# A change to a kernel

A Trainium2 kernel in Tile for eight cores. Each change is traced through the code before it is run; then its result is given, and at the end why.

## The inputs

From the reference program:

~~~python
D_MODEL = 1024
BATCH = 1
SEQ = 512
DEPTH = 1
NORM_EPS = 1e-6
D_FF = 2816
ATTN_HEAD_DIM = 64
ATTN_HEADS_PER_GROUP = 4
ATTN_GROUPS = ((128, 1), (512, 4), (2048, 16))
N_ATTN_GROUPS = 3
ATTN_WIDTH = N_ATTN_GROUPS * ATTN_HEADS_PER_GROUP * ATTN_HEAD_DIM
ATTN_OUT_WIDTH = ATTN_HEADS_PER_GROUP * ATTN_HEAD_DIM
ROPE_THETA = 500000.0
ROPE_DIM = ATTN_HEAD_DIM // 4
RWKV_HEAD_DIM = 64
RWKV_WIDTH = D_MODEL
RWKV_HEADS = RWKV_WIDTH // RWKV_HEAD_DIM
DECAY_LORA = 64
ICLR_LORA = 64
GATE_LORA = 160
RWKV_GN_EPS = 64e-5
RWKV_STREAM = 3 * RWKV_WIDTH + DECAY_LORA + ICLR_LORA + GATE_LORA
IN_COLS = 3 * ATTN_WIDTH + RWKV_STREAM + 2 * D_MODEL
kernel_name = 'hybrid_dilated_attn_rwkv7_macaron'
_drawn_inputs = setup_float32
def setup_float32(seed: int = 0) -> dict:
    key = jax.random.key(0)
    ks = iter(jax.random.split(key, 40))
    f32 = jnp.float32
    def nrm(shape, scale):
        return jax.random.normal(next(ks), shape, f32) * scale
    def gain(shape):
        return 1.0 + 0.05 * jax.random.normal(next(ks), shape, f32)
    L, D, F = DEPTH, D_MODEL, D_FF
    RW, H, N = RWKV_WIDTH, RWKV_HEADS, RWKV_HEAD_DIM
    return {
        'x': nrm((BATCH, SEQ, D), 1.0),
        'ffn1_norm': gain((L, D)),
        'ffn1_w_gate': nrm((L, D, F), D ** -0.5),
        'ffn1_w_up': nrm((L, D, F), D ** -0.5),
        'ffn1_w_down': nrm((L, F, D), F ** -0.5),
        'mix_norm': gain((L, D)),
        'w_in': nrm((L, D, IN_COLS), D ** -0.5),
        'gate_bias': nrm((L, 2 * D), 0.1),
        'attn_w_up': nrm((L, ATTN_OUT_WIDTH, D), ATTN_OUT_WIDTH ** -0.5),
        'rwkv_mu': jax.random.uniform(next(ks), (L, RWKV_STREAM), f32),
        'rwkv_w0': jax.random.uniform(next(ks), (L, RW), f32, -6.0, -1.0),
        'rwkv_w2': nrm((L, DECAY_LORA, RW), 0.1 * DECAY_LORA ** -0.5),
        'rwkv_a0': nrm((L, RW), 0.1),
        'rwkv_a2': nrm((L, ICLR_LORA, RW), 0.1 * ICLR_LORA ** -0.5),
        'rwkv_g2': nrm((L, GATE_LORA, RW), GATE_LORA ** -0.5),
        'rwkv_k_k': 0.85 + 0.05 * jax.random.normal(next(ks), (L, RW), f32),
        'rwkv_k_a': gain((L, RW)),
        'rwkv_r_k': nrm((L, H, N), 0.1),
        'rwkv_ln_w': gain((L, RW)),
        'rwkv_ln_b': nrm((L, RW), 0.02),
        'rwkv_w_out': nrm((L, RW, D), RW ** -0.5),
        'w_o': nrm((L, D, D), D ** -0.5),
        'ffn2_norm': gain((L, D)),
        'ffn2_w_gate': nrm((L, D, F), D ** -0.5),
        'ffn2_w_up': nrm((L, D, F), D ** -0.5),
        'ffn2_w_down': nrm((L, F, D), F ** -0.5),
        'final_norm': gain((D,)),
    }
def setup_float32(seed=0):
    import zlib
    import numpy as np
    out = dict(_drawn_inputs(seed))
    spreads = {}
    factors = {'gate_bias': 4.987,
     'rwkv_w2': 8.0,
     'rwkv_a0': 4.375,
     'rwkv_a2': 4.751,
     'rwkv_k_k': 4.424,
     'rwkv_k_a': 3.643,
     'rwkv_ln_w': 4.351,
     'rwkv_ln_b': 8.0,
     'ffn2_norm': 2.961}
    for name, (base, spread) in spreads.items():
        noise = np.random.default_rng([zlib.crc32(name.encode()), seed]).standard_normal(out[name].shape)
        drawn = base * np.exp(spread * noise) if base else spread * noise
        out[name] = jnp.asarray(drawn.astype(out[name].dtype))
    for name, factor in factors.items():
        out[name] = (out[name] * factor).astype(out[name].dtype)
    return out
def setup_inputs():
    return {k: jnp.asarray(v).astype(jnp.bfloat16) for k, v in setup_float32(0).items()}
~~~

## The kernel

This version passes the check below. Parts that the changes do not touch are left out, as marked.

~~~python
import numpy as np
import concourse.bass as bass
from concourse import mybir
FP = mybir.dt.float32
BF = mybir.dt.bfloat16
AF = mybir.ActivationFunctionType
OP = mybir.AluOpType
ALL = ("core_a", "core_b", "hbm")
GROUPS = [list(range(8))]
DBG_NAMES = []
DBG = False
S, D, F = 512, 1024, 2816
FC = F // 8
EPS = 1e-6
GN_EPS = 64e-5
EXPM05 = float(np.exp(-0.5))
PIECES = ((0, 128), (128, 128), (256, 96))
C_R, C_K, C_V, C_L, C_G = 2304, 3328, 4352, 5376, 5664
def input_shard_spec():
    col3 = (None, None, ALL)
    row2 = (None, ALL)
    return {
        "ffn1_w_gate": col3, "ffn1_w_up": col3, "ffn1_w_down": col3,
        "ffn2_w_gate": col3, "ffn2_w_up": col3, "ffn2_w_down": col3,
        "attn_w_up": col3, "rwkv_w2": col3, "rwkv_a2": col3, "rwkv_g2": col3,
        "rwkv_w_out": col3, "w_o": col3,
        "rwkv_w0": row2, "rwkv_a0": row2, "rwkv_k_k": row2, "rwkv_k_a": row2,
        "rwkv_ln_w": row2, "rwkv_ln_b": row2, "mix_norm": row2, "ffn2_norm": row2,
        "rwkv_r_k": (None, ALL, None), "final_norm": (ALL,),
    }
def _bf16(a):
    import ml_dtypes
    return np.ascontiguousarray(a).astype(ml_dtypes.bfloat16)
def _constants():
# ... lines 35 to 51 left out
    P, J = pl[:, None], i64[None, :]
# ... lines 53 to 68 left out
    def rope(pos):
        ang = pos[None, :].astype(np.float64) * inv[:, None]
        c = np.ones((64, len(pos)))
        s = np.zeros((64, len(pos)))
        c[0:8] = c[8:16] = np.cos(ang)
        s[0:8] = s[8:16] = np.sin(ang)
        return np.concatenate([c, c], 0), np.concatenate([s, s], 0)
# ... lines 76 to 94 left out
def kernel(tc, ins, outs):
    nc = tc.nc
    V, A, T, G, SP = nc.vector, nc.scalar, nc.tensor, nc.gpsimd, nc.sync
# ... lines 98 to 101 left out
    HS = (slice(0, 64), slice(64, 128))
    PAT = "R p f -> S p R f"
    LNEXP = "natural_log_exp_and_others"
    def dbg(name, ap):
        if DBG:
            t = nc.dram_tensor("dbg_" + name, list(ap.shape), ap.dtype)
            DBG_NAMES.append("dbg_" + name)
            SP.dma_start(out=t[tuple(slice(None) for _ in ap.shape)], in_=ap)
    ET = mybir.EngineType
    def after(inst, *others, sync=False):
        cls = mybir.DependencyClass.Sync if sync else mybir.DependencyClass.NoSync
        for o in others:
            tc.add_manual_dep(inst.ins, o.ins.name, mybir.DependencyInfo(cls, mybir.DependencyReason.SCHED_ONLY), reason="order")
        return inst
    from contextlib import ExitStack
    with ExitStack() as es:
        sb = es.enter_context(tc.sbuf_pool(name="sb", bufs=1))
        wk = es.enter_context(tc.sbuf_pool(name="wk", bufs=2))
        ps = es.enter_context(tc.psum_pool(name="ps", bufs=1))
        pcur = [sb]
        def st(shape, dt, name, tag=None, pool=None):
            return (pool or pcur[0]).tile(shape, dt, name=name, tag=tag or name)
        def scope(name):
            return tc.sbuf_pool(name=name, bufs=1, reuse_waits="tile")
        def pj(shape=(128, 512), dt=FP):
            return ps.tile(list(shape), dt, name="pj", tag="pj", bufs=3)
        def pkk(shape=(128, 512), dt=FP):
            return ps.tile(list(shape), dt, name="pkk", tag="pkk", bufs=1)
        def ph(H, shape=(128, 512), dt=FP):
            return ps.tile(list(shape), dt, name=f"ph{H}", tag=f"ph{H}", bufs=2)
        pid = SP.partition_id()
        pidg = G.partition_id()
        half_sp = SP.snap(pid % 2)
        j_sp = SP.snap(pid // 2)
        half_t = T.snap(T.partition_id() % 2)
        half_g = G.snap(pidg % 2)
        p1 = scope("p1")
        p1p = p1.__enter__()
        xf = ins["x"].rearrange("b s d -> (b s) d")
        xn = st([128, 4, 1024], BF, "xn", pool=p1p)
        idb = st([128, 256], BF, "idb")
        A.dma_start(out=idb[:], in_=cid_d[:, :])
        ident = idb[:, 0:128]
        blk = idb[:, 128:256]
        grow = st([8, 128], BF, "grow", pool=p1p)
        A.dma_start(out=grow[:], in_=ins["ffn1_norm"][0].rearrange("(a b) -> a b", a=8))
        for t in range(4):
            SP.dma_start(out=xn[:, t, :], in_=xf[t * 128:(t + 1) * 128, :])
        wgu1 = st([128, 8, 2 * FC], BF, "wgu1", pool=p1p)
        SP.dma_start(out=wgu1[:, :, 0:FC], in_=ins["ffn1_w_gate"][0].rearrange("(k p) f -> p k f", p=128))
        SP.dma_start(out=wgu1[:, :, FC:2 * FC], in_=ins["ffn1_w_up"][0].rearrange("(k p) f -> p k f", p=128))
        xo = st([128, 4, 128], BF, "xo", pool=p1p)
        SP.dma_start(out=xo[:], in_=xf.rearrange("(n p) d -> p n d", p=128)[:, :, bass.ds(pid * 128, 128)])
        vrow = st([32, 128], BF, "vrow")
        vidx = {}
        G.memset(vrow[:], 0.0)
        def vload(names, ap, n=128):
            i = len(vidx)
            for q, nm in enumerate(names):
                vidx[nm] = i + q
            G.dma_start(out=vrow[i:i + len(names), 0:n], in_=ap)
        for nm in ("mix_norm", "rwkv_w0", "rwkv_a0", "rwkv_k_k", "rwkv_k_a", "rwkv_ln_w", "rwkv_ln_b", "ffn2_norm"):
            vload([nm], ins[nm][0:1, :])
        vload(["r_k"], ins["rwkv_r_k"].rearrange("a h n -> a (h n)"))
        mu3 = ins["rwkv_mu"][0, 0:3072].rearrange("(a b) -> a b", a=3)
        vload(["mu_r", "mu_k", "mu_v"], mu3[:, bass.ds(pidg * 128, 128)])
        vload(["gbA", "gbR"], ins["gate_bias"][0].rearrange("(a b) -> a b", a=2)[:, bass.ds(pidg * 128, 128)])
        vload(["mu_l0", "mu_l1"], ins["rwkv_mu"][0, 3072:3328].rearrange("(a b) -> a b", a=2))
        vload(["mu_l2"], ins["rwkv_mu"][0:1, 3328:3360], 32)
        def load_down(name, src, pool, deps=None):
            w = st([128, 3, 8, 128], BF, name, pool=pool)
            v = src.rearrange("(r f) d -> f r d", r=8)
            for i, (o, n) in enumerate(PIECES):
                d = SP.dma_start(out=w[0:n, i, :, :], in_=v[o:o + n, :, :])
                if deps:
                    after(d, *deps, sync=True)
            return w
        wd1 = load_down("wd1", ins["ffn1_w_down"][0], p1p)
        cm = st([128, main_np.shape[1]], BF, "cm")
        def K(name):
            o, n = offs[name]
            return cm[:, o:o + n]
        win = ins["w_in"][0].rearrange("(k p) c -> p k c", p=128)
        w_lora = st([128, 8, 288], BF, "w_lora")
        SP.dma_start(out=w_lora[:], in_=win[:, :, C_L:C_L + 288])
        w_rkv = st([128, 3, 8, 128], BF, "w_rkv")
        SP.dma_start(out=w_rkv[:, 0], in_=win[:, :, bass.ds(pid * 128 + C_K, 128)])
        def mm(out, lhsT, rhs, start=True, stop=True):
            return T.matmul(out, lhsT=lhsT, rhs=rhs, start=start, stop=stop)
        eps = st([128, 4], FP, "eps")
        for i, e in enumerate((EPS, GN_EPS, 4 * EPS, 10.0 * float(np.log(2.0)))):
            V.memset(eps[:, i:i + 1], e)
        def rsqrt(out, in_, ei, scale=1.0):
            a = A.activation(out, in_, AF.Ln, scale=scale, bias=eps[0:in_.shape[0], ei:ei + 1])
            b = A.activation(out, out, AF.Exp, scale=-0.5)
            return a, b
        def coll(bufs, sems):
            return tc.collective(replica_groups=GROUPS, shared_outs=bufs, sems=sems)
        def send(cc, sem, out, in_, pat=PAT):
            inc = cc.remote_dma_broadcast_einops(out, in_, remote_sem=sem, repeat=pat)
            cc.wait_inc(sem, inc, acquire=[out])
        mpe = tc.manual_schedule(engines={ET.PE})
        mpe.__enter__()
        A.preload_act_table_set(LNEXP)
        onesf = st([128, 128], BF, "onesf", pool=p1p)
        V.memset(onesf[:], 1.0)
        gcol = st([128, 8], FP, "gcol", pool=p1p)
        gp = ph(0, [128, 8], BF)
        T.transpose(gp[:], grow[:], ident[0:8, 0:8])
        V.tensor_copy(gcol[:], gp[:])
        h1 = st([128, 8, 512], BF, "h1", pool=p1p)
        ss1 = st([128, 4], FP, "ss1")
        rs1 = st([128, 4], FP, "rs1")
        for t in range(4):
            junk = wk.tile([128, 1024], BF, name="junk", tag="b2k", bufs=2)
            A.activation(junk[:], xn[:, t, :], AF.Square, accum_out=ss1[:, t:t + 1])
            tp = ph(t % 2, [128, 8, 128], BF)
            for k in range(8):
                T.transpose(tp[:, k, :], xn[:, t, k * 128:(k + 1) * 128], ident)
            V.tensor_tensor(h1[:, :, t * 128:(t + 1) * 128], tp[:], gcol[:].unsqueeze(2).broadcast_to([128, 8, 128]), OP.mult)
        rsqrt(rs1[:], ss1[:], 0, 1.0 / 1024)
        dg = st([128, 2, 4, 128], BF, "dg", pool=p1p)
        pr1 = ph(0)
        rsb1 = st([128, 512], FP, "rsb1", pool=p1p)
        for t in range(4):
            V.tensor_scalar(dg[:, 0, t, :], ident, rs1[:, t:t + 1], None, OP.mult)
        for t in range(4):
            V.scalar_tensor_tensor(dg[:, 1, t, :], ident, rs1[:, t:t + 1], dg[:, 0, t, :], OP.mult, OP.subtract)
        def token_scales():
            for q in range(2):
                mm(pr1[:], onesf[:], dg[:, q].rearrange("p a b -> p (a b)"), q == 0, q == 1)
            V.tensor_copy(rsb1[:], pr1[:])
        def ffn_hidden(cc, sems, halls, h, wgu, rsb, tag, first, mid=None):
            sit = iter(sems)
            for i, (o, n) in enumerate(PIECES):
                pg, pu = pj(), pj()
                PH = ((pg, o), (pu, FC + o))
                lo, hi = (0, 256), (256, 512)
                if i == 0:
                    seq = [(PH[0], lo), (PH[0], hi), (PH[1], lo), (PH[1], hi)] if first else [(PH[0], lo), (PH[1], lo), (PH[0], hi), (PH[1], hi)]
                elif i == 1:
                    seq = [(PH[0], (0, 512)), (PH[1], (0, 512))]
                else:
                    seq = [(PH[0], lo), (PH[1], lo), (PH[0], hi), (PH[1], hi)]
                for q, ((p_, wo), (c0, c1)) in enumerate(seq):
                    for k in range(8):
                        mm(p_[0:n, c0:c1], wgu[:, k, wo:wo + n], h[:, k, c0:c1], k == 0, k == 7)
                    if i == 0 and q in ((1,) if first else (0, 1)):
                        mid()
                sg = wk.tile([128, 512], BF, name="sg", tag="sg")
                hid = wk.tile([128, 512], BF, name="hid" + tag, tag=f"hid{i}", bufs=1)
                gs = wk.tile([128, 512], FP, name="gs", tag="f32", bufs=2)
                for c0, c1 in ((lo, hi) if i == 2 or (i == 0 and not first) else ((0, 512),)):
                    cs_ = slice(c0, c1)
                    V.tensor_tensor(gs[0:n, cs_], pg[0:n, cs_], rsb[0:n, cs_], OP.mult)
                    silu = A.activation(sg[0:n, cs_], gs[0:n, cs_], AF.Silu)
                    V.tensor_tensor(sg[0:n, cs_], sg[0:n, cs_], rsb[0:n, cs_], OP.mult)
                    V_last = V.tensor_tensor(hid[0:n, cs_], pu[0:n, cs_], sg[0:n, cs_], OP.mult)
                    send(cc, next(sit), halls[i][0:n, :, cs_], hid[0:n, cs_])
                    ffn_hidden.last = V_last
            return silu
        ones16 = st([8, 128], BF, "ones16")
        V.memset(ones16[:], 1.0 / 1024)
        ones_c = st([128, 1], BF, "ones_c")
        V.memset(ones_c[:], 1.0)
        def send_ss(cc, sem, x, ssall, n=512, bank=1):
            sq = wk.tile([128, 512], BF, name="sq", tag="sq")
            pq = ph(bank, [1, 512])
            sso = wk.tile([1, 512], BF, name="sso", tag="sso", bufs=2)
            hv = [slice(c0, c0 + 256) for c0 in range(0, n, 256)]
            for c in hv:
                A.activation(sq[:, c], x[:, c], AF.Square)
                mm(pq[0:1, c], ones_c[:], sq[:, c])
            yield
            for c in hv:
                last = V.tensor_copy(sso[:, c], pq[0:1, c])
            send(cc, sem, ssall, sso[:, 0:n], "R p f -> S (R p) f")
            yield last
        def token_rs(ssall, out, n=512):
            pb = ph(0)
            mm(pb[:, 0:n], ones16[:], ssall[:, 0:n])
            t = wk.tile([128, 512], FP, name="lnrs", tag="f32", bufs=2)
            a = A.activation(t[:, 0:n], pb[:, 0:n], AF.Ln, bias=eps[:, 0:1])
            return pb, (a, A.activation(out, t[:, 0:n], AF.Exp, scale=-0.5))
        xall = st([128, 8, 512], BF, "xall")
        ssall = st([8, 512], BF, "ssall")
        x1 = st([128, 512], FP, "x1")
        xg = st([128, 512], BF, "xg")
        halls = [st([128, 8, 512], BF, f"halla{i}", pool=p1p) for i in range(3)]
        vec = st([128, 32], FP, "vec")
        vd = st([128, 8], FP, "vd")
        def vc(name, n=128):
            i = vidx[name]
            return vec[0:n, i:i + 1]
        with coll([h[:] for h in halls] + [xall[:], ssall[:]], 7) as cc:
            silu1 = ffn_hidden(cc, cc.sems, halls, h1, wgu1, rsb1, "a", True, mid=token_scales)
            for i, c0 in ((1, C_R), (2, C_V)):
                after(SP.dma_start(out=w_rkv[:, i], in_=win[:, :, bass.ds(pid * 128 + c0, 128)]), ffn_hidden.last, sync=True)
            xoT = st([128, 512], BF, "xoT", pool=p1p)
            tp = ph(1, [128, 4, 128], BF)
            for t in range(4):
                T.transpose(tp[:, t, :], xo[:, t, :], ident)
            V.tensor_copy(xoT[:], tp[:].rearrange("p a b -> p (a b)"))
            vps = ph(1, [128, 32], BF)
            T.transpose(vps[:], vrow[:], ident[0:32, 0:32])
            V.tensor_copy(vec[:], vps[:])
            for i, nm in enumerate(("rwkv_w0", "rwkv_a0", "rwkv_k_a")):
                V.tensor_scalar(vd[:, i:i + 1], vc(nm), 0.5, None, OP.mult)
            V.tensor_scalar(vd[:, 3:4], vc("rwkv_k_a"), -0.5, 1.0, OP.mult, OP.add)
            V.tensor_scalar(vd[:, 4:5], vc("gbA"), 0.5, None, OP.mult)
            V.tensor_scalar(vd[:, 5:6], vc("gbR"), 0.5, None, OP.mult)
            V.tensor_scalar(vd[:, 6:7], vc("mix_norm"), 0.5, None, OP.mult)
            V.tensor_scalar(vd[:, 7:8], vc("ffn2_norm"), 0.5, None, OP.mult)
            xog = st([128, 512], FP, "xog", pool=p1p)
            V.tensor_scalar(xog[:], xoT[:], vc("mix_norm"), None, OP.mult)
            om = st([128, 8], FP, "om", pool=sb)
            for i, nm in enumerate(("mu_r", "mu_v", "mu_l1", "mu_l2", "mu_l0", "mu_k")):
                V.tensor_scalar(om[:, i:i + 1], vc(nm), -1.0, 1.0, OP.mult, OP.add)
            pds = [ph(0, [128, 256]) for _ in range(2)]
            for grp in ((0, 1), (2,)):
                for H in range(2):
                    for i in grp:
                        n = PIECES[i][1]
                        for r in range(8):
                            mm(pds[H][:], wd1[0:n, i, r, :], halls[i][0:n, r, H * 256:(H + 1) * 256], i == 0 and r == 0, i == 2 and r == 7)
            tl1 = after(A.preload_act_table_set(LNEXP), silu1)
            for H in range(2):
                hs = slice(H * 256, (H + 1) * 256)
                f = [lambda: V.scalar_tensor_tensor(xg[:, hs], pds[H][:], vd[:, 6:7], xog[:, hs], OP.mult, OP.add),
                     lambda: V.scalar_tensor_tensor(x1[:, hs], pds[H][:], 0.5, xoT[:, hs], OP.mult, OP.add)]
                for g_ in f if H == 0 else f[::-1]:
                    g_()
                send(cc, cc.sems[4 + H], xall[:, :, hs], xg[:, hs])
            dbg("x1", x1[:])
            ssi = list(send_ss(cc, cc.sems[6], x1, ssall[:]))[-1]
        def late(out, in_):
            after(SP.dma_start(out=out, in_=in_), ssi, sync=True)
        w2 = st([128, 128], BF, "w2")
        late(w2[0:64, :], ins["rwkv_w2"][0])
        late(w2[64:128, :], ins["rwkv_a2"][0])
        w_at = st([128, 8, 9, 64], BF, "w_at")
        def load_at(sls):
            for sl, (part, g) in sls:
                late(w_at[:, :, sl, :], win[:, :, bass.ds(j_sp * 64 + part * 768 + g * 256, 64)])
        slots = list(enumerate(((1, 0), (2, 0), (0, 1), (0, 2), (1, 1), (1, 2), (2, 1), (2, 2), (0, 0))))
        late(cm[:], cmain_d[:, :])
        cpc = st([128, pc_np.shape[2]], BF, "cpc")
        late(cpc[:, 0:512], cpc_d[bass.ds(half_sp, 1), :, 0:512].rearrange("a p f -> (a p) f"))
        load_at(slots[:2])
        g2 = st([128, 2, 128], BF, "g2")
        late(g2[:, 0, :], ins["rwkv_g2"][0][0:128, :])
        late(g2[0:32, 1, :], ins["rwkv_g2"][0][128:160, :])
        load_at(slots[2:])
        late(cpc[:, 512:], cpc_d[bass.ds(half_sp, 1), :, 512:].rearrange("a p f -> (a p) f"))
        w_g = st([128, 2, 8, 128], BF, "w_g")
        for i in range(2):
            late(w_g[:, i], win[:, :, bass.ds(pid * 128 + C_G + i * 1024, 128)])
        w_up = st([64, 4, 128], BF, "w_up")
        late(w_up[:], ins["attn_w_up"][0].rearrange("(j p) c -> p j c", p=64))
        w_out = st([128, 8, 128], BF, "w_out")
        late(w_out[:], ins["rwkv_w_out"][0].rearrange("(k p) c -> p k c", p=128))
        w_o = st([128, 8, 128], BF, "w_o")
        late(w_o[:], ins["w_o"][0].rearrange("(k p) c -> p k c", p=128))
        gfin = st([128, 128], BF, "gfin")
        late(gfin[:], ins["final_norm"][:].unsqueeze(0).broadcast_to([128, 128]))
        wgu2 = st([128, 8, 2 * FC], BF, "wgu2")
        late(wgu2[:, :, 0:FC], ins["ffn2_w_gate"][0].rearrange("(k p) f -> p k f", p=128))
        late(wgu2[:, :, FC:2 * FC], ins["ffn2_w_up"][0].rearrange("(k p) f -> p k f", p=128))
        wd2 = load_down("wd2", ins["ffn2_w_down"][0], sb, [ssi])
        x2 = st([128, 512], FP, "x2")
        x2b = st([128, 512], BF, "x2b")
        x2g = st([128, 512], BF, "x2g")
        x2all = xall
        mall = st([128, 8, 512], BF, "mall")
        ss2all = [st([8, 256], BF, f"ss2all{q}") for q in range(2)]
        rsb2 = st([128, 512], FP, "rsb2")
        p1.__exit__(None, None, None)
        pmx = scope("pmx")
# ... lines 380 to 383 left out
        def proj(wfn, n=128, rhs=None, out=None, src=None):
            p = pj() if out is None else out
            for k in range(8):
                mm(p[0:n, :] if out is None else p, wfn(k), src[:, k, :] if rhs is None else rhs(k), k == 0, k == 7)
            return p
        c3 = lambda ap: ap.rearrange("p (m i) -> p m i", i=64)
# ... lines 390 to 398 left out
        tha = st([128, 512], BF, "tha")
        cs = st([128, 512], FP, "cs")
        kn = st([128, 512], BF, "kn")
        e2 = st([128, 512], BF, "e2")
        pc = st([128, 8], FP, "pc")
        at = st([128, 512], BF, "at")
        bt = st([128, 512], BF, "bt")
# ... lines 406 to 408 left out
        def raw(p, wfn, H):
            for k in range(8):
                r = mm(p[:, H * 256:(H + 1) * 256], wfn(k), xall[:, k, H * 256:(H + 1) * 256], k == 0, k == 7)
            return r
        WL, WK, WR, WV = (lambda k: w_lora[:, k, 0:128]), (lambda k: w_rkv[:, 0, k, :]), (lambda k: w_rkv[:, 1, k, :]), (lambda k: w_rkv[:, 2, k, :])
# ... lines 414 to 417 left out
        HB = (slice(0, 256), slice(256, 512))
# ... lines 419 to 424 left out
        def zs(p, z, cut=False):
            for c in (HB if cut else (slice(0, 512),)):
                V.tensor_tensor(z[:, c], p[:, c], rsbh[:, c], OP.mult)
        def mix_a(q, z, omc, mu, n=128):
            ab = oall[:, q:q + 2, :] if isinstance(q, int) else q
            V.tensor_scalar(ab[0:n, 0, :], z[0:n, :], omc, None, OP.mult)
            V.tensor_scalar(ab[0:n, 1, :], z[0:n, :], mu, None, OP.mult)
        def mix_b(e, q, o, n=128):
            ab = oall[:, q:q + 2, :] if isinstance(q, int) else q
            e.tensor_copy(o[0:n, 0:1], ab[0:n, 0, 0:1])
            e.tensor_tensor(o[0:n, 1:512], ab[0:n, 0, 1:512], ab[0:n, 1, 0:511], OP.add)
        def mix(q, z, o, omc, mu):
            mix_a(q, z, omc, mu)
            mix_b(V, q, o)
        zl0 = st([128, 512], BF, "zl0")
        kz = st([128, 512], BF, "kz")
        zr = [wk.tile([128, 512], BF, name="zr", tag="zr", bufs=3) for _ in range(3)]
        p_l, p_k, p_r = pj(), pj(), pj()
        raw(p_l, WL, 0)
        raw(p_k, WK, 0)
# ... lines 445 to 451 left out
        raw(p_r, WR, 0)
        pu_ = ph(0)
        mm(pu_[:], w2[0:64, :], zl0[0:64, :])
        pa_ = ph(1)
        mm(pa_[:], w2[64:128, :], zl0[64:128, :])
        thw = wk.tile([128, 512], FP, name="thw", tag="f32", bufs=2)
# ... lines 458 to 463 left out
        kk = wk.tile([128, 512], BF, name="kk", tag="kk", bufs=1)
        ksq = wk.tile([128, 512], BF, name="ksq", tag="sq")
        V.tensor_scalar(kk[:], kz[:], vc("rwkv_k_k"), None, OP.mult)
        V.tensor_tensor(ksq[:], kk[:], kk[:], OP.mult)
        lw = wk.tile([128, 512], FP, name="lw", tag="f32", bufs=2)
        V.tensor_scalar(lw[:], thw[:], 1.0, -0.5 * EXPM05, OP.add, OP.mult)
        rm = rmask[:].rearrange("p a b -> p (a b)")
        def scan(H):
            V.tensor_tensor_scan(cs[:, HB[H]], rm[:, HB[H]], lw[:, HB[H]], 0.0, OP.mult, OP.add)
        p_v = pj()
        raw(p_v, WV, 0)
        pk = ph(0)
        mm(pk[:], blk, ksq[:])
        raw(p_v, WV, 1)
        inv = wk.tile([128, 512], FP, name="inv", tag="inv", bufs=1)
        invh = wk.tile([128, 512], BF, name="invh", tag="d", bufs=2)
        nak = wk.tile([128, 512], BF, name="nak", tag="d", bufs=2)
# ... lines 481 to 503 left out
        def b4(name, n=4, w=64):
            return K(name).unsqueeze(1).broadcast_to([128, n, w])
        def f4(ap):
            return ap.rearrange("p n h i -> p (n h) i")
        big, bigK, nat, ATs, cur, aoff, az, Wt = [{} for _ in range(8)]
        def tk(H, n, c):
            o = H * 256 + n * 128 + c * 64
            return slice(o, o + 64)
        def b4c(name, o, w, n=2):
            return K(name)[:, o:o + w].unsqueeze(1).broadcast_to([128, n, w])
        def stage_A(H):
            B = st([128, 2, 2, 2, 64], BF, f"big{H}")
            ATc = st([128, 2, 2, 64], BF, f"ATc{H}")
            T0 = st([128, 2, 2, 2, 64], BF, f"T0{H}")
            ps_ = [ph(H, [128, 2, 2, 64]) for _ in range(2)]
            for h in range(2):
                for n in range(2):
                    for c in range(2):
                        t = tk(H, n, c)
                        mm(ps_[h][HS[c], n, 0, :], at[HS[h], t], bt[HS[h], t])
                        mm(ps_[h][HS[c], n, 1, :], bt[HS[h], t], at[HS[h], t])
            return lambda: mask_A(H, B, ATc, T0, ps_)
        def mask_A(H, B, ATc, T0, ps_):
            for h in range(2):
                V.tensor_tensor(B[:, :, h].rearrange("p n a i -> p n (a i)"), ps_[h][:].rearrange("p n a i -> p n (a i)"), b4c("mab", 0, 128), OP.mult)
            big[H] = B
            V.tensor_tensor(f4(ATc[:]), B[:, :, :, 1, :].rearrange("p n h i -> p (n h) i"), b4("m4t"), OP.mult)
            V.tensor_tensor(f4(T0[:, 1]), f4(ATc[:]), b4("eye64"), OP.add)
            ATs[H] = ATc
            cur[H] = T0
        def stage_off(H, s):
            aoff[H, s] = st([128, 2, 2, 64], BF, f"aoff{H}{s}")
            G.tensor_tensor(f4(aoff[H, s][:]), big[H][:, :, :, 1, :].rearrange("p n h i -> p (n h) i"), b4(f"mk{s}"), OP.mult)
        def item_K(H, h):
            if h == 0:
                bigK[H] = st([128, 2, 2, 3, 64], BF, f"bigK{H}")
            p = pkk([128, 2, 3, 64])
            for n in range(2):
                for c in range(2):
                    t = tk(H, n, c)
                    mm(p[HS[c], n, 0, :], kt[HS[h], t], at[HS[h], t])
                    mm(p[HS[c], n, 1, :], kt[HS[h], t], rt[HS[h], t])
                    mm(p[HS[c], n, 2, :], bt[HS[h], t], rt[HS[h], t])
            V.tensor_tensor(bigK[H][:, :, h].rearrange("p n a i -> p n (a i)"), p[:].rearrange("p n a i -> p n (a i)"), b4c("mkr", 0, 192), OP.mult)
        def item_N(H, part):
            if part == 0:
                nat[H] = st([128, 4, 2, 128], BF, f"nat{H}")
            p = pkk([128, 2, 2, 128], BF)
            for q, src in enumerate(((bt, at), (kt, vz))[part]):
                for n in range(2):
                    o = H * 256 + n * 128
                    T.transpose(p[:, q, n, :], src[:, o:o + 128], ident)
            A.copy(nat[H][:, 2 * part:2 * part + 2], p[:])
        def item_Z(H):
            Z = st([128, 2, 2, 64], BF, f"Z{H}")
            p = pkk([128, 2, 2, 64])
            for n in range(2):
                for c in range(2):
                    for h in range(2):
                        mm(p[HS[c], n, h, :], bigK[H][HS[c], n, h, 0, :], nat[H][HS[c], 3, n, HS[h]])
            A.copy(Z[:], p[:])
            az[H] = Z
        def each(H, f):
            for n in range(2):
                for c in range(2):
                    for h in range(2):
                        f(n, c, h)
        def round_X(H, s):
            pX = ph(H, [128, 2, 2, 64])
            T_ = cur[H]
            if s == 1:
                each(H, lambda n, c, h: mm(pX[HS[c], n, h, :], ATs[H][HS[c], n, h, :], big[H][HS[c], n, h, 0, :]))
            else:
                each(H, lambda n, c, h: mm(pX[HS[c], n, h, :], aoff[H, s][HS[c], n, h, :], T_[HS[c], 0, n, h, :]))
            X = wk.tile([128, 2, 2, 64], BF, name="X", tag=f"X{H}", bufs=2)
            V.tensor_tensor(f4(X[:]), f4(pX[:]), b4("eye64"), OP.add)
            return X
        def round_T(H, s, X):
            T_ = cur[H]
            last = s == 32
            pT = ph(H, [128, 2, 2, 2, 64])
            if not last:
                each(H, lambda n, c, h: mm(pT[HS[c], 0, n, h, :], T_[HS[c], 1, n, h, :], X[HS[c], n, h, :]))
            each(H, lambda n, c, h: mm(pT[HS[c], 1, n, h, :], X[HS[c], n, h, :], T_[HS[c], 1, n, h, :]))
            nT = wk.tile([128, 2, 2, 2, 64], BF, name="nT", tag=f"nT{H}", bufs=2)
            q = slice(1, 2) if last else slice(0, 2)
            A.copy(nT[:, q], pT[:, q])
            cur[H] = nT
        MT = st([128, 8, 64], BF, "MT")
        Np = st([128, 8, 64], FP, "Np")
        GT = st([128, 8, 64], BF, "GT")
        Y12 = st([128, 8, 64], BF, "Y12")
        Sst = st([128, 8, 64], BF, "Sst")
        def par(t, H, c):
            return t[:].rearrange("p (H n c) i -> p H n c i", H=2, c=2)[:, H, :, c, :]
        def stage_W(H):
            W = st([128, 2, 2, 2, 64], BF, f"W{H}")
            p = ph(H, [128, 2, 2, 2, 64])
            each(H, lambda n, c, h: mm(p[HS[c], 0, n, h, :], cur[H][HS[c], 1, n, h, :], nat[H][HS[c], 1, n, HS[h]]))
            each(H, lambda n, c, h: mm(p[HS[c], 1, n, h, :], cur[H][HS[c], 1, n, h, :], az[H][HS[c], n, h, :]))
            A.copy(W[:], p[:])
            Wt[H] = W
        def stage_M(H):
            W, N_ = Wt[H], nat[H]
            for c in range(2):
                p = ph(H, [128, 2, 2, 64])
                for n in range(2):
                    for h in range(2):
                        mm(p[HS[h], 0, n, :], W[HS[c], 0, n, h, :], N_[HS[c], 0, n, HS[h]])
                        mm(p[HS[h], 1, n, :], N_[HS[c], 0, n, HS[h]], W[HS[c], 1, n, h, :], True, False)
                        mm(p[HS[h], 1, n, :], N_[HS[c], 2, n, HS[h]], N_[HS[c], 3, n, HS[h]], False, True)
                V.tensor_tensor(par(MT, H, c), p[:, 0], b4("eye64", 2), OP.add)
                pcv = pc[:].rearrange("p (H n c) -> p H n c", H=2, c=2)[:, H, :, c]
                V.tensor_tensor(par(Np, H, c), p[:, 1], pcv.unsqueeze(2).broadcast_to([128, 2, 64]), OP.mult)
        def stage_G(H, c):
            W, N_ = Wt[H], nat[H]
            p = pkk([128, 2, 2, 64])
            for n in range(2):
                for h in range(2):
                    mm(p[HS[h], 0, n, :], W[HS[c], 0, n, h, :], bigK[H][HS[c], n, h, 2, :])
                    mm(p[HS[h], 1, n, :], W[HS[c], 1, n, h, :], bigK[H][HS[c], n, h, 2, :], True, False)
                    mm(p[HS[h], 1, n, :], N_[HS[c], 3, n, HS[h]], bigK[H][HS[c], n, h, 1, :], False, True)
            V.tensor_tensor(par(GT, H, c), p[:, 0], rt[:].rearrange("p (H n c i) -> p H n c i", H=2, c=2, i=64)[:, H, :, c, :], OP.add)
            A.copy(par(Y12, H, c), p[:, 1])
        def state(m):
            if m == 0:
                V.tensor_copy(Sst[:, 1, :], Np[:, 0, :])
                return
            p = ph(m // 4, [128, 64])
            for h in range(2):
                mm(p[HS[h], :], MT[HS[h], m, :], Sst[HS[h], m, :])
            V.scalar_tensor_tensor(Sst[:, m + 1, :], p[:], pc[:, m:m + 1], Np[:, m, :], OP.mult, OP.add)
        orw = st([128, 512], BF, "orw")
        fillers = []
        def stage_Y(H):
            hs = HB[H]
            Yb = st([128, 4, 64], BF, f"Yb{H}")
            p = ph(H, [128, 4, 64])
            for q in range(4):
                m = H * 4 + q
                if m:
                    for h in range(2):
                        mm(p[HS[h], q, :], Sst[HS[h], m, :], GT[HS[h], m, :])
            q0 = 1 if H == 0 else 0
            V.tensor_tensor(Yb[:, q0:4], p[:, q0:4], Y12[:, H * 4 + q0:H * 4 + 4], OP.add)
            if H == 0:
                V.tensor_copy(Yb[:, 0], Y12[:, 0])
            yield
            pce = ph(H, [128, 256])
            mm(pce[:], K("cen"), Yb[:].rearrange("p m i -> p (m i)"))
            ysq = wk.tile([128, 256], BF, name="ysq", tag="ysq")
            A.activation(ysq[:], pce[:], AF.Square)
            yield
            pvv = ph(H, [128, 256])
            mm(pvv[:], K("blkm"), ysq[:])
            rst = wk.tile([128, 256], FP, name="rst", tag="rst")
            rsqrt(rst[:], pvv[:], 1)
            yield
            yn = wk.tile([128, 256], BF, name="yn", tag="yn")
            V.scalar_tensor_tensor(yn[:], pce[:], vc("rwkv_ln_w"), rst[:], OP.mult, OP.mult)
            V.tensor_tensor(yn[:], yn[:], bon[:, hs], OP.add)
            V.tensor_tensor(orw[:, hs], yn[:], gg[:, hs], OP.mult)
            send(cc, sems[H], oall[:, :, hs], orw[:, hs])
        bon = st([128, 512], BF, "bon")
        gg = st([128, 512], BF, "gg")
        ato = st([64, 256], BF, "ato")
        def projg(out, wfn, rhs):
            for q, k in enumerate(range(8)):
                mm(out, wfn(k), rhs(k), q == 0, q == 7)
                yield out.shape[-1] * 0.00052
# ... lines 674 to 688 left out
        def stream_p():
# ... lines 690 to 692 left out
            for i, (n, nm_, c0) in enumerate(((128, "mu_l1", 128), (32, "mu_l2", 256))):
                pz = pj()
                yield from projg(pz[0:n, :], lambda k: w_lora[:, k, c0:c0 + n], xhr)
                def job1(pz=pz, n=n, i=i, nm_=nm_):
                    zn = wk.tile([128, 512], BF, name="zn", tag="zr", bufs=3)
                    A.copy(zn[0:n, :], pz[0:n, :])
                    zab = wk.tile([128, 2, 512], BF, name="zab", tag="f32", bufs=2)
                    vjobs.append(lambda: V.tensor_tensor(zn[0:n, :], zn[0:n, :], rsbh[0:n, :], OP.mult))
                    vjobs.append(lambda: mix_a(zab[:], zn, om[0:n, 2 + i:3 + i], vc(nm_, n), n))
                    vjobs.append(lambda: job2(n, i, zab[:]))
                def job2(n, i, zab):
                    o = st([128, 512], BF, f"zl{i + 1}")
                    mix_b(V, zab, o, n)
                    V.tensor_scalar(o[0:n, :], o[0:n, :], -80.0, None, OP.max)
                    zls[i] = o
                    done.add(f"zl{i}")
                vjobs.append(job1)
            pkv = pj()
            yield from projg(pkv[:], wsl(0, 2), xhr)
            def jkv():
                A.copy(kv0[:], pkv[:])
                vjobs.insert(0, jkv2)
            def jkv2():
                V.tensor_tensor(kv0[:], kv0[:], rsbh[:], OP.mult)
                done.add("kv0")
            vjobs.insert(0, jkv)
            pqk = pj()
            yield from projg(pqk[:, 0:256], wsl(2, 4), xqr)
            yield from projg(pqk[:, 256:512], wsl(4, 6), xqr)
            A.copy(qk[:].rearrange("p a b -> p (a b)"), pqk[:])
            done.add("qk")
            pqv = pj()
            yield from projg(pqv[:, 0:256], wsl(6, 8), xqr)
            yield from projg(pqv[0:64, 256:512], wsl(8, 9), xqr)
            def jqv():
                V.tensor_tensor(v12[:], pqv[:, 0:256], rsq[:], OP.mult)
                A.copy(q0[:], pqv[0:64, 256:512])
                done.add("qkv")
            vjobs.insert(0, jqv)
        def rope(x, xo_, n, N, cos, sin, two):
            v = (lambda ap: ap.rearrange("p (a b) -> p a b", a=2)) if two else (lambda ap: ap)
            G.tensor_tensor(v(xo_), v(x), cos, OP.mult)
            p = pj()
            mm(p[0:n, 0:N], K("perm")[0:n, 0:n], x)
            t = wk.tile([128, 512], BF, name="rp", tag="rp")
            V.tensor_tensor(v(t[0:n, 0:N]), v(p[0:n, 0:N]), sin, OP.mult)
            yield
            V.tensor_tensor(xo_, xo_, t[0:n, 0:N], OP.add)
        def stream_q():
# ... lines 742 to 744 left out
            r3 = rope(kv0[0:64, :], k0r[:], 64, 512, K("cosn")[0:64], K("sinn")[0:64], False)
            while "kv0" not in done:
                yield
            yield
            next(r3)
            yield
            pv = pj([128, 4, 64], BF)
            for t in range(4):
                T.transpose(pv[:, t, :], kv0[64:128, t * 128:(t + 1) * 128], ident[64:128, 64:128])
            A.copy(v0n[:], pv[:])
            next(r3, None)
            while "qk" not in done:
                yield
            yield
# ... lines 759 to 761 left out
            for g in range(2):
                G.tensor_copy(qz[HS[g], g, :], qkr[HS[g], 0:256])
            while "qkv" not in done:
                yield
            yield
            next(r2)
            next(r2, None)
            done.add("r2")
            while "go" not in done:
                yield
            nm = [wk.tile([128, 8], FP, name="nm", tag="nm") for _ in range(2)]
            s0 = [pj(), pj()]
            def rmax(rr, q):
                V.reduce_max(nm[rr][:, q:q + 1], s1[:, rr * 256:(rr + 1) * 256] if q else s0[rr][:], axis=mybir.AxisListType.X)
            for rr in range(2):
                mm(s0[rr][:], ident, amask(rr)[:, 0:512], True, False)
                mm(s0[rr][:], q0r[:, rr * 128:(rr + 1) * 128], k0r[:], False, True)
            s1 = None
            yield
            s1 = pj()
            for rr in range(2):
                qs = slice(rr * 128, (rr + 1) * 128)
# ... lines 784 to 803 left out
            for rr in range(2):
                n_ = nm[rr]
                s1r = s1[:, rr * 256:(rr + 1) * 256]
                pr = wk.tile([128, 768], BF, name="pr", tag="pr")
                prs.append(pr)
                for q, (s_, o, w) in enumerate(((s0[rr][:], 0, 512), (s1r, 512, 256))):
                    A.activation(pr[:, o:o + w], s_, AF.Exp, scale=0.125, bias=n_[:, 2:3], accum_out=n_[:, 3 + q:4 + q])
                yield
            pps, prTs = [], []
            for rr in range(2):
# ... lines 814 to 817 left out
                yield
                pp = pj([128, 6, 128], BF)
                for t in range(6):
                    T.transpose(pp[:, t, :], prs[rr][:, t * 128:(t + 1) * 128], ident)
                prT = wk.tile([128, 6, 128], BF, name="prT", tag="prT")
# ... lines 823 to 825 left out
            for rr in range(2):
                qs = slice(rr * 128, (rr + 1) * 128)
                pat = pj([64, 128])
                for t in range(6):
                    lv = v0n[:, t, :] if t < 4 else v12n[:, rr, (t - 4) * 64:(t - 3) * 64]
                    mm(pat[:], lv, prTs[rr][:, t, :], t == 0, t == 5)
                V.tensor_copy(ato[:, qs], pat[:])
                yield
            while "cc" not in done:
                yield
            send(cc, sems[2], atall[:], ato[:])
            done.add("att")
        def stream_z():
            for i, n in enumerate((128, 32)):
                while f"zl{i}" not in done:
                    yield
                yield
                ez = wk.tile([128, 512], FP, name="ez", tag="f32", bufs=2)
# ... lines 844 to 852 left out
                yield
            while "G" not in done:
                yield
            pg2 = pj()
            mm(pg2[:], g2[:, 0, :], zls[0][:], True, False)
            mm(pg2[:], g2[0:32, 1, :], zls[1][0:32, :], False, True)
            A.copy(gg[:], pg2[:])
            done.add("z")
        def bonus():
            pbn = pj()
            mm(pbn[:], blkr[:], rk[:])
            yield
            V.tensor_tensor(bon[:], pbn[:], vz[:], OP.mult)
            V.tensor_scalar(bon[:], bon[:], vc("rwkv_ln_b"), None, OP.add)
        rk = st([128, 512], BF, "rk")
        def rk_():
            G.tensor_tensor(rk[:], rz[:], kf[:], OP.mult)
        def spin(n):
            pd = pkk()
            for q in range(n):
                mm(pd[:], ident, cm[:, 0:512])
        def gate(i, mk, cuts):
            p = mk()
            for k in range(8):
                mm(p[:], w_g[:, i, k, :], xall[:, k, :], k == 0, k == 7)
                if k in cuts:
                    yield
            gt = st([128, 512], BF, f"gate{i}")
            gates.append(gt)
            yield
            V.tensor_tensor(gt[:], p[:], rsbh[:], OP.mult)
        sp_, sq_, sz_ = stream_p(), stream_q(), stream_z()
        credit = [0.0]
        def fill(us, q=True):
            if q:
                if vjobs:
                    vjobs.pop(0)()
                next(sz_, None)
                next(sq_, None)
            credit[0] += us
            while credit[0] > 0:
                c = next(sp_, None)
# ... lines 895 to 907 left out
        SS = (1, 4, 8, 16, 32)
# ... lines 909 to 912 left out
        def jv1():
            zv = wk.tile([128, 512], BF, name="zr", tag="zr", bufs=3)
            A.copy(zv[:], p_v[:])
            vjobs.insert(0, lambda: (V.tensor_tensor(zv[:], zv[:], rsbh[:], OP.mult), mix_a(6, zv, ov, mv), mix_b(G, 6, vz)))
# ... lines 917 to 926 left out
        def job_rk():
            V.tensor_tensor(c3(rt[:]), c3(rz[:]), e1[:, :, 1:65], OP.mult)
            V.tensor_tensor(kt[:], kf[:], e2[:], OP.mult)
        def job_pool():
            for H, s_ in ((0, 16), (1, 16), (0, 32), (1, 32)):
                stage_off(H, s_)
            rk_()
        jobs = iter([job_rk, lambda: item_K(0, 0), lambda: (item_K(0, 1), job_pool()), lambda: item_K(1, 0),
                     lambda: item_K(1, 1), lambda: item_N(0, 1), lambda: item_N(1, 1), lambda: item_Z(0), lambda: item_Z(1), lambda: None])
        for q, sr in enumerate(SS):
            round_T(0, sr, X0)
            X1 = round_X(1, sr)
            next(jobs)()
            fill(0.5)
            if q < 4:
                X0 = round_X(0, SS[q + 1])
            else:
                stage_W(0)
            round_T(1, sr, X1)
            next(jobs)()
            fill(0.5)
        cc2 = coll([oall[:], mall[:], atall[:], x2all[:], ss2all[0][:], ss2all[1][:]], 9)
        cc = cc2.__enter__()
        sems = list(cc.sems)
        done.add("cc")
        stage_M(0)
        stage_W(1)
        state(0)
        fill(0.8)
        state(1)
        stage_M(1)
        state(2)
        fill(1.5)
        g0 = gate(0, pj, (2, 5))
        stage_G(0, 0)
        state(3)
        fill(0.3)
        next(g0)
        stage_G(0, 1)
        state(4)
        next(g0)
        stage_G(1, 0)
        state(5)
        while not {"zl", "r2"} <= done:
            fill(0.3)
        state(6)
        stage_G(1, 1)
        next(g0)
        done |= {"G", "go"}
        bn = bonus()
        next(bn)
        next(g0, None)
        next(bn, None)
        y0 = stage_Y(0)
        next(y0)
        next(sq_)
        y1 = stage_Y(1)
        next(y0)
        next(y1)
        next(sq_)
        next(y0)
        next(y1)
        next(sq_)
        g1 = gate(1, pkk, ())
        next(g1)
        next(sq_)
        while "z" not in done:
            next(sz_, None)
        next(sq_)
        next(g1, None)
        next(sq_)
        next(y0, None)
        spin(2)
        next(sq_)
        next(y1)
        spin(2)
        while "att" not in done:
            next(sq_, None)
        next(y1, None)
        A.preload_act_table_set("exp_and_others")
        for i in (1, 0):
            A.activation(gates[i][:], gates[i][:], AF.Tanh, scale=0.5, bias=vd[:, 4 + i:5 + i])
        x1h = st([128, 512], FP, "x1h")
        V.tensor_scalar(x1h[:], x1[:], vc("ffn2_norm"), None, OP.mult)
        pyrs = [ph(H, [128, 256]) for H in range(2)]
        mRs = [wk.tile([128, 256], BF, name="mR", tag="mR") for H in range(2)]
        def y_rwkv(H):
            hs = slice(H * 256, (H + 1) * 256)
            for k in range(8):
                mm(pyrs[H][:], w_out[:, k, :], oall[:, k, hs], k == 0, k == 7)
            V.scalar_tensor_tensor(mRs[H][:], gates[1][:, hs], 1.0, pyrs[H][:], OP.add, OP.mult)
        spin(2)
        y_rwkv(0)
        spin(3)
        pya = pj()
        for hh in range(2):
            for jj in range(4):
                mm(pya[:, hh * 256:(hh + 1) * 256], w_up[:, jj, :], atall[:, 2 * jj + hh, :], jj == 0, jj == 3)
        mA = st([128, 512], BF, "mA")
        V.scalar_tensor_tensor(
            mA[:].rearrange("p (l q) -> p q l", q=4), gates[0][:].rearrange("p (l q) -> p q l", q=4), 1.0,
            pya[:].rearrange("p (q l) -> p q l", q=4), OP.add, OP.mult)
        mg = st([128, 512], BF, "mg")
        for H in range(2):
            hs = slice(H * 256, (H + 1) * 256)
            if H:
                y_rwkv(1)
            V.tensor_tensor(mg[:, hs], mA[:, hs], mRs[H][:], OP.add)
            send(cc, sems[3 + H], mall[:, :, hs], mg[:, hs])
        A.preload_act_table_set(LNEXP)
        spin(5)
        pxs = []
        for H in range(2):
            px = ph(H, [128, 256])
            for k in range(8):
                mm(px[:], w_o[:, k, :], mall[:, k, HB[H]], k == 0, k == 7)
            pxs.append(px)
        def x2_(H):
            V.scalar_tensor_tensor(x2[:, HB[H]], pxs[H][:], 0.5, x1[:, HB[H]], OP.mult, OP.add)
        def x2g_(H):
            V.scalar_tensor_tensor(x2g[:, HB[H]], pxs[H][:], vd[:, 7:8], x1h[:, HB[H]], OP.mult, OP.add)
            send(cc, sems[5 + H], x2all[:, :, HB[H]], x2g[:, HB[H]])
        x2g_(0)
        x2_(0)
        q0_ = send_ss(cc, sems[7], x2[:, HB[0]], ss2all[0][:], 256)
        next(q0_)
        x2_(1)
        spin(2)
        q1_ = send_ss(cc, sems[8], x2[:, HB[1]], ss2all[1][:], 256, 0)
        next(q1_)
        next(q0_, None)
        x2g_(1)
        next(q1_, None)
        dbg("x2", x2[:])
        A.copy(x2b[:], x2[:])
        cc2.__exit__(None, None, None)
        pmx.__exit__(None, None, None)
        p2 = scope("p2")
        pcur[0] = p2p = p2.__enter__()
        halls = [st([128, 8, 512], BF, f"hallb{i}") for i in range(3)]
        fall = st([128, 8, 4, 129], BF, "fall")
        cc3 = coll([h[:] for h in halls] + [fall[:]], 7)
        cc = cc3.__enter__()
        sems = list(cc.sems)
        rs_i = iter(range(2))
        def token_scales2():
            H = next(rs_i)
            token_rs(ss2all[H], rsb2[:, H * 256:(H + 1) * 256], 256)
            if H == 1:
                A.preload_act_table_set("silu_and_others")
        if True:
            hid2 = ffn_hidden(cc, sems, halls, x2all, wgu2, rsb2, "b", False, mid=token_scales2)
        pf = [ph(q % 2, [128, 128]) for q in range(4)]
        for t in range(4):
            mm(pf[t][:], x2b[:, t * 128:(t + 1) * 128], K("ident2"), True, False)
        for i, (o, n) in enumerate(PIECES[:2]):
            for r in range(8):
                for t in range(4):
                    mm(pf[t][:], halls[i][0:n, r, t * 128:(t + 1) * 128], wd2[0:n, i, r, :], False, False)
        fin = st([128, 4, 129], BF, "fin")
        fss = st([128, 4], FP, "fss")
        of = outs[0].rearrange("b s d -> (b s) d")
        n = PIECES[2][1]
        tlf = after(A.preload_act_table_set(LNEXP), hid2)
        for t in range(4):
            for r in range(8):
                mm(pf[t][:], halls[2][0:n, r, t * 128:(t + 1) * 128], wd2[0:n, 2, r, :], False, r == 7)
            junk = wk.tile([128, 128], BF, name="fj", tag="fj")
            after(A.activation(junk[:], pf[t][:], AF.Square, accum_out=fss[:, t:t + 1]), tlf)
            V.tensor_tensor(fin[:, t, 0:128], pf[t][:], gfin[:], OP.mult)
            V.tensor_copy(fin[:, t, 128:129], fss[:, t:t + 1])
            if t % 2:
                send(cc, sems[5 + t // 2], fall[:, :, t - 1:t + 1, :], fin[:, t - 1:t + 1, :], "R p t f -> S p R t f")
        fs = st([128, 2, 4], FP, "fs")
        for u in range(2):
            V.reduce_sum(fs[:, u, 0:2], fall[:, :, 2 * u:2 * u + 2, 128].rearrange("p r t -> p t r"), axis=mybir.AxisListType.X)
            rsqrt(fs[:, u, 2:4], fs[:, u, 0:2], 2, 1.0 / 1024)
            for t in (2 * u, 2 * u + 1):
                ot = st([128, 8, 128], BF, f"ot{t}")
                V.tensor_scalar(ot[:], fall[:, :, t, 0:128], fs[:, u, 2 + t % 2:3 + t % 2], None, OP.mult)
                SP.dma_start(out=of[t * 128:(t + 1) * 128, :], in_=ot[:].rearrange("p r d -> p (r d)"))
        cc3.__exit__(None, None, None)
        p2.__exit__(None, None, None)
        mae.__exit__(None, None, None)
        mpe.__exit__(None, None, None)
~~~

## The check

Each version is built for the chip and then run in the instruction-level simulator with its race detector on. The run must end, and the outputs must be finite and agree with the reference within bounds. A version can fail by a data race, a semaphore race, a deadlock, NaN or inf, wrong values, a read of memory that it has not written, or a refusal by the build. The simulator fills memory that was never written with NaN and refuses most reads of bytes that still belong to an earlier tile. Tile gives a tile its slot at its first write; tiles of one tag take their slots in the order in which the code first writes them, while other ready work may be reordered; a deadlock over slots is found when the kernel is built.

## Change 1, to the kernel above

~~~diff
--- before.py
+++ after.py
@@ -234,7 +234,7 @@
         def ffn_hidden(cc, sems, halls, h, wgu, rsb, tag, first, mid=None):
             sit = iter(sems)
             for i, (o, n) in enumerate(PIECES):
-                pg, pu = pj(), pj()
+                pg, pu = pj(), (ph(1) if i == 1 and not first else pj())
                 PH = ((pg, o), (pu, FC + o))
                 lo, hi = (0, 256), (256, 512)
                 if i == 0:
@@ -1065,7 +1065,7 @@
         pcur[0] = p2p = p2.__enter__()
         halls = [st([128, 8, 512], BF, f"hallb{i}") for i in range(3)]
         fall = st([128, 8, 4, 129], BF, "fall")
-        cc3 = coll([h[:] for h in halls] + [fall[:]], 7)
+        cc3 = coll([h[:] for h in halls] + [fall[:]], 8)
         cc = cc3.__enter__()
         sems = list(cc.sems)
         rs_i = iter(range(2))
@@ -1084,7 +1084,6 @@
                 for t in range(4):
                     mm(pf[t][:], halls[i][0:n, r, t * 128:(t + 1) * 128], wd2[0:n, i, r, :], False, False)
         fin = st([128, 4, 129], BF, "fin")
-        fss = st([128, 4], FP, "fss")
         of = outs[0].rearrange("b s d -> (b s) d")
         n = PIECES[2][1]
         tlf = after(A.preload_act_table_set(LNEXP), hid2)
@@ -1092,18 +1091,19 @@
             for r in range(8):
                 mm(pf[t][:], halls[2][0:n, r, t * 128:(t + 1) * 128], wd2[0:n, 2, r, :], False, r == 7)
             junk = wk.tile([128, 128], BF, name="fj", tag="fj")
-            after(A.activation(junk[:], pf[t][:], AF.Square, accum_out=fss[:, t:t + 1]), tlf)
+            after(A.activation(junk[:], pf[t][:], AF.Square, accum_out=fin[:, t, 128:129]), tlf)
             V.tensor_tensor(fin[:, t, 0:128], pf[t][:], gfin[:], OP.mult)
-            V.tensor_copy(fin[:, t, 128:129], fss[:, t:t + 1])
-            if t % 2:
-                send(cc, sems[5 + t // 2], fall[:, :, t - 1:t + 1, :], fin[:, t - 1:t + 1, :], "R p t f -> S p R t f")
+            if t:
+                u0 = 0 if t == 1 else t
+                send(cc, sems[4 + t], fall[:, :, u0:t + 1, :], fin[:, u0:t + 1, :], "R p t f -> S p R t f")
         fs = st([128, 2, 4], FP, "fs")
-        for u in range(2):
-            V.reduce_sum(fs[:, u, 0:2], fall[:, :, 2 * u:2 * u + 2, 128].rearrange("p r t -> p t r"), axis=mybir.AxisListType.X)
-            rsqrt(fs[:, u, 2:4], fs[:, u, 0:2], 2, 1.0 / 1024)
-            for t in (2 * u, 2 * u + 1):
+        for us in ((0, 1), (2,), (3,)):
+            a, b = us[0], us[-1] + 1
+            V.reduce_sum(fs[:, 0, a:b], fall[:, :, a:b, 128].rearrange("p r t -> p t r"), axis=mybir.AxisListType.X)
+            rsqrt(fs[:, 1, a:b], fs[:, 0, a:b], 2, 1.0 / 1024)
+            for t in us:
                 ot = st([128, 8, 128], BF, f"ot{t}")
-                V.tensor_scalar(ot[:], fall[:, :, t, 0:128], fs[:, u, 2 + t % 2:3 + t % 2], None, OP.mult)
+                V.tensor_scalar(ot[:], fall[:, :, t, 0:128], fs[:, 1, t:t + 1], None, OP.mult)
                 SP.dma_start(out=of[t * 128:(t + 1) * 128, :], in_=ot[:].rearrange("p r d -> p (r d)"))
         cc3.__exit__(None, None, None)
         p2.__exit__(None, None, None)
~~~

### Trace

**Step 1. The hunks in order.**
- `pg, pu = pj(), (ph(1) if i == 1 and not first else pj())`: in the second FFN only, piece 1's up tile moves from tag `pj` (3 slots) to tag `ph1` (2 slots).
- `cc3 = coll(..., 8)`: one more semaphore.
- `fss` (FP, [128, 4]) is removed.
- The Square's `accum_out` becomes `fin[:, t, 128:129]`, a bf16 SBUF column, and the DVE copy into that column goes.
- The last sends become three: tokens 0 and 1 on `sems[5]`, token 2 on `sems[6]`, token 3 on `sems[7]`.
- The tail loops over `(0,1),(2,),(3,)`. `fs` stays [128, 2, 4], with plane 0 for sums and plane 1 for scales, both indexed by t.

**Step 2. PSUM budget and the shape of the moved tile.** The tags are pj 3, pkk 1, ph0 2 and ph1 2, which make 8 banks, and no count changes. `ph(1)` defaults to (128, 512) FP: 2048 bytes per partition, one bank. For i = 1, n = 128, and the sequence is `(PH[0], (0, 512)), (PH[1], (0, 512))`, so eight matmuls fill all 512 columns with start at k = 0 and stop at k = 7. The DVE reads `pu[0:n, cs_]` over (0, 512). Every byte read was written, and no other live tile shares the bank, so `first_mm` clears nobody else's group.

**Step 3. Can the ph1 slots deadlock?** The first writes of tag ph1 near the end are `px` for H = 1, then `pq` of `send_ss(..., 256)` with bank 1, then the new `pu`, then `pf[1]`, then `pf[3]`.
- `px` is last read by `x2_(1)` and `x2g_(1)`. `pq` is read by the two `sso` copies in `next(q0_, None)`. All are DVE operations coded before `cc3`, and their inputs come from earlier PE work, so `pu` gets a slot.
- `pu` is last read by `V.tensor_tensor(hid..., pu..., sg...)` in piece 1. That needs `gs`, Silu and piece 1's matmuls, all preceding the `pf` matmuls in the manually ordered PE stream.
- `pf[1]` and `pf[3]` need both slots. One waits for the piece 1 product, which does not depend on either `pf` tile.

No wait points forward in PE order.

**Step 4. Does the mid callback collide with it?** `token_scales2` runs at i = 0, q = 0 and 1, and calls `token_rs`, whose `pb = ph(0)`. It uses the other tag. Its two tiles are written before piece 1. No tag ph1 tile arises between `pu` and `pf[1]`.

**Step 5. The shorter pj sequence.** The second FFN formerly took six pj tiles and now takes five: piece 0 takes two, piece 1 one, piece 2 two. Piece 2's `pg` and `pu` need slots released by the readers of piece 0 or of earlier work. Those readers are DVE operations on matmuls already issued, and `pya` was read by `mA` long before. Space and order are eased here. The first FFN has `first=True`, so its conditional still yields `pj()`.

**Step 6. Semaphore count.** With `first` False, `ffn_hidden` sends twice for i = 0, once for i = 1 and twice for i = 2: five calls of `next(sit)`, using sems 0 to 4. The tail sends use `sems[4 + t]`: t = 1 gives 5, t = 2 gives 6, t = 3 gives 7. That makes 8 distinct semaphores, matching the new argument. `cc2` already asks for 9. Each has one send and one `cc.wait_inc(sem, inc, acquire=[out])`, so no two sends can satisfy one wait.

**Step 7. Send shapes and coverage.** At t = 0 nothing is sent. At t = 1, u0 = 0: out is `fall[:, :, 0:2, :]`, [128, 8, 2, 129], and in is `fin[:, 0:2, :]`. At t = 2, u0 = 2: [128, 8, 1, 129] from [128, 1, 129]. At t = 3 likewise with 3:4. The union is t = 0 to 3, with no overlap. The pattern still has four input axes including R, one now of size 1. Token 3 starts at 3·129·2 = 774 bytes, a multiple of 2 though not of 4; the Trainium skill asks that an SBUF operand start at a multiple of its element size, which is 2 for bf16.

**Step 8. Is the accumulator output into bf16 legal and right?** `fin[:, t, 128:129]` starts at 256, 514, 772 and 1030 bytes, all even. It is in SBUF, so the PSUM rule on 4-byte writes does not apply. The Trainium skill's ScalarE activation-table page says that the accumulator output adds the fp32 results in the engine's accumulator, and lists bf16 operands and the accumulator output as working the same whichever table is read. Rounding therefore falls on the stored total. Formerly that total went through FP `fss` and was rounded to bf16 by `V.tensor_copy`, so the transmitted precision is comparable. Could the builder refuse a bf16 destination as low-precision accumulation? No printed line uses a bf16 `accum_out` (`ss1`, `n_` and old `fss` are FP), and the skill does not state such a rule for an activation. It remains a risk without a line proving it.

**Step 9. Who writes fin before each send?** Columns 0:128 of token t come from the DVE multiply by `gfin`, column 128 from the ACT Square. Both are tracked writers of the slice that `send` reads, so removing the DVE copy leaves the send with a direct ACT dependency instead of one through the DVE. The two writers touch disjoint bytes. Both read `pf[t]` from the same bank on two engines, a pair that Tile's bank tracking serializes within one tensor. The wait attached to the removed copy concerned only `fss`, which has no remaining reader or writer.

**Step 10. The tail by hand.**
- us = (0, 1): a = 0, b = 2. The reduction input is [128, 2, 8] after rearrangement, the output `fs[:, 0, 0:2]`. `rsqrt` writes `fs[:, 1, 0:2]`, and `ot0` and `ot1` read `fs[:, 1, 0:1]` and `fs[:, 1, 1:2]`.
- us = (2,): a = 2, b = 3. Input [128, 1, 8], output `fs[:, 0, 2:3]`; the scale is read at `fs[:, 1, 2:3]`.
- us = (3,): the same at column 3.

Every scale is written before its read and none is overwritten. The output is FP, so the reduction itself is not narrowed. The sum over eight ranks with scale 1/1024 and eps index 2 (4·EPS) is unchanged. Each trip reads only the `fall` slice acquired by its own send. Ln and Exp both belong to the preloaded `LNEXP` set.

**Step 11. Order on ACT.** Each Square keeps its `after(..., tlf)` edge, and the added Ln/Exp pair needs received data, dependent on all peers' sends. Could a pair of token 0 and 1 on ACT stand in front of the Square of token 3? Even then its data needs only the sends at t = 1, whose Squares precede it. There is no cycle between cores.

**Step 12. Weighing.** Slot, semaphore and index arithmetic all close. The riskiest new access is the bf16 `accum_out`: its bytes are legally aligned, and the send's read of `fin[:, u0:t + 1, :]` follows it as a tracked dependency. A builder refusal there is possible but not supported by a printed line. The forecast is that the version passes.

Verdict before the run: it passes the check (chance of passing: 77 in 100).

### Result

The version was refused by the build.

~~~text
ValueError: Not accumulating in float32! This might be a precision bug. Fix or silence `with nc.allow_low_precision(reason=...):`
~~~

## Trying a fix

Step 8 names this risk, and step 12 discounts it. "Not accumulating in float32!" fits the Square's `accum_out=fin[:, t, 128:129]`, since `fin` is BF. It is the only printed accumulator that the change narrowed. The total needs an FP destination before its rounding, so `fss` and the copy return.

~~~diff
--- before.py
+++ after.py
@@ -1085,4 +1085,5 @@
                     mm(pf[t][:], halls[i][0:n, r, t * 128:(t + 1) * 128], wd2[0:n, i, r, :], False, False)
         fin = st([128, 4, 129], BF, "fin")
+        fss = st([128, 4], FP, "fss")
         of = outs[0].rearrange("b s d -> (b s) d")
         n = PIECES[2][1]
@@ -1092,6 +1093,7 @@
                 mm(pf[t][:], halls[2][0:n, r, t * 128:(t + 1) * 128], wd2[0:n, 2, r, :], False, r == 7)
             junk = wk.tile([128, 128], BF, name="fj", tag="fj")
-            after(A.activation(junk[:], pf[t][:], AF.Square, accum_out=fin[:, t, 128:129]), tlf)
+            after(A.activation(junk[:], pf[t][:], AF.Square, accum_out=fss[:, t:t + 1]), tlf)
             V.tensor_tensor(fin[:, t, 0:128], pf[t][:], gfin[:], OP.mult)
+            V.tensor_copy(fin[:, t, 128:129], fss[:, t:t + 1])
             if t:
                 u0 = 0 if t == 1 else t
~~~

The Square now accumulates into FP `fss`, and the restored `V.tensor_copy` fills column 128 before each send, as in the passing version. The 16 bytes per partition of `fss` fitted before. The refusal hid everything later: the `ph(1)` tile, 8 semaphores and the sends of one token are still untried. Their slots, counts and ranges agree by hand, so a pass is likely. Chance of passing: 87 in 100.

The patched version passed the check.

The pass confirms that the bf16 accumulator destination was the only fault this check met, and that the kept slot move, 8 semaphores and sends of a single `t` pass together; none was tested alone, nor was the patched version run on a chip. One `t` is a block of 128 tokens, so the try's "sends of one token" are sends of one such block. It cures the fault without silencing the rule. It gives up the Square's direct write into `fin`; an `A.copy` from `fss` could narrow on ACT instead.

## Why change 1 failed

The deciding rule comes from the builder's message: an activation's accumulator output must be float32 unless `nc.allow_low_precision` is declared. Before the change the FP tile `fss` met it, and `V.tensor_copy` rounded the finished total to bf16. `V.reduce_sum(fs[:, 0, a:b], ...)` writes FP too, so the new tail accumulates in float32 as well.

On a chip. The build refuses this version, so no program exists and nothing reaches a chip.

The trace in hindsight. Step 8 went wrong. It asked the right question, "Could the builder refuse a bf16 destination as low-precision accumulation?", and then let it go as "a risk without a line proving it". It leaned on the activation-table page, which says that bf16 operands and the accumulator output work the same whichever table is read. That statement is about tables and the engine, and a builder may refuse what the engine can do.

The step had itself counted the evidence: `ss1`, `n_` and the old `fss` are all FP. The kernel before the change also spent a `V.tensor_copy` per `t` to narrow afterwards, and the check lists a refusal by the build among the ways a version fails. None of this proved a refusal, but together it made one more likely than the forecast allowed. Step 12 repeats the error by calling the refusal unsupported and weighing byte alignment and dependencies instead.

Step 3 also miscounts the readers of `pq`: with n = 256 the list `hv` has one slice, so `next(q0_, None)` makes one `sso` copy, not two; its conclusion about the slot still holds. Where the trace speaks of token 0 to token 3, each is a block of 128 tokens; its shapes and byte offsets are right for such blocks. The counts in steps 2, 6 and 7 hold on recount, and the patched version keeps those edits and passes.

To carry over. When a change redirects an activation's `accum_out` to save a copy, check the destination tile's dtype: this builder refuses a bf16 accumulator output of an activation without `nc.allow_low_precision`, even if the engine adds in fp32.
